# A change to a kernel

A Trainium2 kernel in Tile. Each change is traced through the code before it is run; then its result is given, and at the end why.

## The inputs

From the reference program:

~~~python
D_MODEL = 1024
BATCH = 1
SEQ = 256
DEPTH = 2
N_A = DEPTH // 2
N_B = DEPTH - N_A
MEM_LEN = 256
MEM_HEADS = 4
MEM_HEAD_DIM = D_MODEL // 8
MEM_WIDTH = MEM_HEADS * MEM_HEAD_DIM
CONV_DIM = D_MODEL
CONV_WIDTH = 3
FOX_HEADS = 8
FOX_HEAD_DIM = D_MODEL // FOX_HEADS
FOX_WIDTH = FOX_HEADS * FOX_HEAD_DIM
D_FF = ((8 * D_MODEL // 3 + 255) // 256) * 256
Q_BLOCK = 128
RMS_EPS = 1e-6
NEG_INF = float(np.finfo(np.float32).min)
DEPTH_2 = 1
N_DIFF_HEADS = 4
DIFF_HEAD_DIM = 64
DIFF_WIDTH = N_DIFF_HEADS * 2 * DIFF_HEAD_DIM
N_MLA_HEADS = 4
MLA_NOPE_DIM = 128
MLA_ROPE_DIM = 64
MLA_QK_DIM = MLA_NOPE_DIM + MLA_ROPE_DIM
MLA_V_DIM = 128
MLA_Q_RANK = 384
MLA_KV_RANK = 256
MLA_WIDTH = N_MLA_HEADS * MLA_V_DIM
MIX_WIDTH = DIFF_WIDTH + MLA_WIDTH
IN_WIDTH = 3 * DIFF_WIDTH + MLA_Q_RANK + MLA_KV_RANK + MLA_ROPE_DIM
IN_SPLITS = [DIFF_WIDTH, 2 * DIFF_WIDTH, 3 * DIFF_WIDTH,
             3 * DIFF_WIDTH + MLA_Q_RANK, 3 * DIFF_WIDTH + MLA_Q_RANK + MLA_KV_RANK]
def setup_inputs(seed=0):
    out = dict(first_inputs(seed))
    for name, value in second_inputs(seed + 1).items():
        if name != "x":
            out[name + "_2"] = value
    for name, value in third_inputs(seed + 2).items():
        if name != "x":
            out[name + "_3"] = value
    return out
def setup_inputs(seed=0):
    import zlib
    import numpy as np
    out = dict(_drawn_inputs(seed))
    spreads = {}
    factors = {'mem_norm': 7.947,
     'kv_norm': 4.986,
     'g_q_lat_2': 3.062,
     'rel_bias_3': 2.693,
     'norm_mix_w_3': 5.851,
     'norm_ffn_w_3': 12.444,
     'a_log_3': 3.061,
     'dt_bias_3': 8.0,
     'gdn_norm_w_3': 8.0,
     'q_norm_w_3': 8.0,
     'k_norm_w_3': 8.0,
     'router_b_3': 37.893,
     'b1_3': 23.916,
     'b2_3': 64.0}
    for name, (base, spread) in spreads.items():
        noise = np.random.default_rng([zlib.crc32(name.encode()), seed]).standard_normal(out[name].shape)
        drawn = base * np.exp(spread * noise) if base else spread * noise
        out[name] = __import__('jax').numpy.asarray(drawn.astype(out[name].dtype))
    for name, factor in factors.items():
        out[name] = (out[name] * factor).astype(out[name].dtype)
    return out
~~~

## The kernel

This version passes the check below. Parts that the changes do not touch are left out, as marked.

~~~python
import math
from contextlib import ExitStack
from itertools import chain
import numpy as np
import concourse.bacc as bacc
import concourse.bass as bass
import concourse.tile as tile
from concourse import mybir
from concourse.bass_utils import run_bass_kernel_spmd
F32 = mybir.dt.float32
F32R = mybir.dt.float32r
BF16 = mybir.dt.bfloat16
# ... lines 13 to 16 left out
T = 256
D = 1024
NF = 22
EPS = 1e-6
# ... lines 21 to 38 left out
def cat(units):
    u = list(units)
    if len(u) % 2:
        u.append(np.zeros((128, UNIT), np.float32))
# ... lines 43 to 45 left out
def staggered(gu, dn):
    o = []
    for j in range(NF + 1):
        if j < NF:
            o += [gu[j][:, :UNIT], gu[j][:, UNIT:]]
        if j:
            o.append(dn[j - 1])
# ... lines 53 to 66 left out
    o, at = {}, 0
# ... lines 68 to 87 left out
    for qb, at, n in ((0, 0, 128), (1, 128, 256)):
# ... lines 89 to 113 left out
    same = p[:, None] // 64 == p[None, :] // 64
# ... lines 115 to 130 left out
def levels():
    p, j = np.arange(128) % 64, np.arange(64)
    m = []
    for b in (1, 2, 4, 8, 16, 32):
        m.append((p[:, None] // (2 * b) == j[None, :] // (2 * b)) & (p[:, None] // b % 2 == 0)
# ... lines 136 to 153 left out
CONST2 = {n: CONST.pop(n) for n in ("rel", "cos", "sin", "rot")}
# ... lines 155 to 256 left out
class Norm:
    urgent = warm = False
    def __init__(s, net, x, weight=None, eps=D * EPS):
        s.net, s.x, s.weight, s.eps = net, x, weight, eps
    def sums(s, c):
        n = s.net
        if c == 0 and not s.urgent:
            s.sum = n.sp.tile([128, T], F32, name="ssum", tag="ssum", bufs=1)
        q = n.sp.tile([128, T], F32, name="sq", tag="sq", bufs=2) if s.urgent or c else s.sum
        n.nc.scalar.activation(q, s.x[:, c], AF.Square,
                               scale=1.0 if s.weight is None else s.weight[:, c:c + 1])
        if c and not s.urgent:
            n.nc.vector.tensor_add(s.sum, s.sum, q)
        if c == 7 or s.urgent:
            if c == 0 or not s.urgent:
                s.p = n.bank("ssq", (128, 256), "aux", 1)
            n.nc.tensor.matmul(s.p, n.c("ones")[:, :128], q if s.urgent else s.sum,
                               start=c == 0 or not s.urgent, stop=c == 7)
        if c == 7:
            s.rstd = n.cp.tile([128, T], F32, name="rstd", tag="rstd", bufs=2)
            s.exp = n.rsqrt(s.rstd, s.p, s.eps, math.sqrt(D), warm=s.warm)
class Gained(Norm):
    def __init__(s, net, x, gain, shift=None):
        super().__init__(net, x)
        s.gain, s.shift, s.urgent = gain, shift, shift is not None
        s.parts = [t[:, :, :T if shift is None else T + 2] for t in net.xparts()]
        if shift is not None:
            for i in range(2):
                hi, lo = (t[:, :, T + i] for t in s.parts)
                net.nc.vector.tensor_copy(hi, shift)
                net.nc.vector.tensor_sub(lo, shift, hi.bitcast(F32))
    def step(s, c):
        s.net.gain1(*s.parts, s.x, s.gain, c)
        s.sums(c)
class Modulated(Norm):
    urgent = warm = True
    def __init__(s, net, x, gain, mod, n, into):
        super().__init__(net, x)
        s.a, s.shift = net.modcols(gain, mod, n)
        s.xa = into
    def step(s, c):
        s.sums(c)
        s.net.nc.scalar.activation(s.xa[:, c], s.x[:, c], AF.Copy, scale=s.a[:, c:c + 1])
    def finish(s):
        nc, xa = s.net.nc, s.xa
        for c in range(8):
            nc.vector.tensor_mul(xa[:, c], xa[:, c], s.rstd)
            nc.scalar.activation(xa[:, c], xa[:, c], AF.Identity, bias=s.shift[:, c:c + 1])
            if c % 2 == 0:
                s.net.busy(xa[:, c], "acc0", 1)
class Renormed(Gained):
    def __init__(s, net, x, final, gain, mod, n):
        nc = net.nc
        a, shift = net.modcols(gain, mod, n)
        b, t = (net.cp.tile([128, 8], F32, name=f"re{i}", tag=f"re{i}") for i in range(2))
        nc.vector.tensor_mul(b, a, final)
        super().__init__(net, x, b, shift)
        s.weight = net.cp.tile([128, 8], F32, name="rew", tag="rew")
        v = net.cp.tile([128, 8], F32, name="rev", tag="rev")
        nc.vector.tensor_mul(v, final, final)
        nc.vector.tensor_scalar(v, v, EPS, None, op0=ALU.add)
        with net.tc.issue_after(net.primed.ins):
# ... lines 319 to 332 stand in the diff
        s.nc, s.tc, s.I, s.O = nc, tc, I, O
        E = ctx.enter_context
        s.cp = E(tc.tile_pool(name="cp", bufs=1))
        s.wp = E(tc.tile_pool(name="wp", bufs=1))
        s.xp = E(tc.tile_pool(name="xp", bufs=1))
        s.ps = E(tc.tile_pool(name="ps", bufs=1, space=PSUM))
        s.side = iter(())
        s.cut = 2
        s.mods = {}
        s.small = s.cp.tile([128, SMW], F32, name="small")
        nc.scalar.dma_start(s.small, I["small"])
    def pools(s, ctx, eb=2):
        s.EB = eb
        s.sp = ctx.enter_context(s.tc.tile_pool(name="sp", bufs=2))
        s.ap = ctx.enter_context(s.tc.tile_pool(name="ap", bufs=1))
    def sm(s, n):
        return s.small[:, SM[n][0]:SM[n][1]]
    def c(s, n):
        if n in CO:
            return s.const[:, CO[n][0]:CO[n][1]]
        o = CO2 if n in CO2 else CO3
# ... lines 354 to 357 left out
    def bank(s, name="mm", shape=(128, 512), tag="mm", bufs=3):
        return s.ps.tile(list(shape), F32, name=name, tag=tag, bufs=bufs)
# ... lines 360 to 371 left out
        w = s.wp.tile([128, 2 * UNIT], F32, name="raw", tag="raw", bufs=RAWS)
# ... lines 373 to 379 left out
    def parted(s, w):
        hi = s.wp.tile([128, UNIT], F32R, name="whi", tag="whi", bufs=5)
        lo = s.wp.tile([128, UNIT], F32R, name="wlo", tag="wlo", bufs=5)
        for i in range(s.cut):
            c = slice(i * UNIT // s.cut, (i + 1) * UNIT // s.cut)
            s.nc.scalar.activation(hi[:, c], w[:, c], AF.Copy)
            s.nc.vector.tensor_sub(lo[:, c], w[:, c], hi[:, c].bitcast(F32))
        return hi, lo
    def split(s, hi, lo, x):
        a = s.nc.scalar.activation(hi, x, AF.Copy)
        s.nc.vector.tensor_sub(lo, x, hi.bitcast(F32))
        return a
    def mm3(s, out, w, x, first, last):
        mm = s.nc.tensor.matmul
        mm(out, w[0], x[0], start=first, stop=False, skip_group_check=True)
        mm(out, w[0], x[1], start=False, stop=False, skip_group_check=True)
        mm(out, w[1], x[0], start=False, stop=last, skip_group_check=True)
    def xparts(s):
        return [s.xp.tile([128, 8, T + 2], F32R, name=n, tag="xg" + n[1], bufs=1) for n in ("xh", "xl")]
    def gain1(s, hi, lo, x, g, c):
        h = hi[:, c, :T]
        s.nc.scalar.activation(h, x[:, c], AF.Copy, scale=g[:, c:c + 1])
# ... lines 402 to 408 left out
    def rstd(s, x, n, chunks, scale=1.0, lhs=None, name="rstd", tables=False):
# ... lines 410 to 416 left out
        r = (s.cp if name == "rstd" else s.sp).tile([128, T], F32, name=name, tag=name, bufs=2)
        if tables:
            s.tables(LN_EXP, sq)
        exp = s.rsqrt(r, p, n * EPS, math.sqrt(n) * scale)
        if tables:
            s.tables(SILU, exp)
        return r
    def rsqrt(s, r, p, eps, scale, tag="n", warm=False):
        k = (scale / 2) ** (1 / 3)
        nc = s.nc
        t = s.sp.tile(list(r.shape), F32, name="nt", tag=tag + "t", bufs=1)
        y = s.sp.tile(list(r.shape), F32, name="ny", tag=tag + "y", bufs=1)
        busy = s.busy if warm else lambda a: None
        nc.scalar.activation(t, p, AF.Ln, bias=eps)
        busy(t)
        exp = nc.scalar.activation(y, t, AF.Exp, bias=math.log(k), scale=-0.5)
        busy(y)
        nc.vector.scalar_tensor_tensor(t, y, -1.0, y, op0=ALU.mult, op1=ALU.mult)
        busy(t)
        nc.vector.scalar_tensor_tensor(t, p, eps, t, op0=ALU.add, op1=ALU.mult)
        busy(t)
        nc.vector.scalar_tensor_tensor(r, t, 3 * k * k, y, op0=ALU.add, op1=ALU.mult)
        busy(r)
        return exp
    def busy(s, a, *bank):
        s.nc.tensor.matmul(s.bank("warm", (128, T), *bank), s.c("ones")[:, :128], a, start=True, stop=True)
    def tables(s, name, after=None):
# ... lines 444 to 446 left out
        else:
            with s.tc.issue_after(after.ins):
# ... lines 449 to 453 left out
    def ffn(s, nm, w, residual, start=None):
        nc = s.nc
        xg = nm.parts
        acc = s.acc()
        act = {}
        def up(j):
# ... lines 460 to 464 left out
            if j == 0 and start is None:
                s.projs([next(w), next(w)], xg, ps)
            else:
                for i in range(2):
                    s.projs([next(w)], xg, ps[i:i + 1])
            if j == 0:
                if start is not None:
                    start()
                s.early = nm.exp
                s.tables(SILU, nm.exp)
            a = s.sp.tile([128, T], F32, name="fa", tag="A")
            (g, _), (u, _) = ps
            b = s.sp.tile([128, T], F32, name="fb", tag="B")
            nc.vector.tensor_mul(a, g[:, :T], nm.rstd)
            if nm.shift is None:
                nc.scalar.activation(a, a, AF.Silu)
                nc.vector.tensor_mul(b, u, nm.rstd)
                nc.vector.tensor_mul(a, a, b)
            else:
                gc, uc = s.shifted(g), s.shifted(u)
                nc.scalar.activation(a, a, AF.Silu, bias=gc)
                nc.vector.tensor_mul(b, u[:, :T], nm.rstd)
                nc.vector.scalar_tensor_tensor(a, b, uc, a, op0=ALU.add, op1=ALU.mult)
            ah = s.sp.tile([128, T], F32R, name="fh", tag="C")
            al = s.sp.tile([128, T], F32R, name="fl", tag="D")
            last = s.split(ah, al, a)
            if j == NF - 1:
                s.tables(LN_EXP, last)
            act[j] = (ah, al)
        def down(j):
            d = next(w)
            for c in range(8):
                cs = slice(c * 128, c * 128 + 128)
                s.mm3(acc[c // 2][:, c % 2], (d[0][:, cs], d[1][:, cs]), act[j],
                      j == 0 and c % 2 == 0, j == NF - 1)
        for j in range(NF + 1):
# ... lines 501 to 504 left out
            next(s.side, None)
        for c in range(8):
            residual(c, acc[c // 2][:, c % 2])
    def shifted(s, p, scale=1.0):
        c = s.sp.tile([128, 1], F32, name="shc", tag="shc", bufs=4)[:p.shape[0]]
        s.nc.vector.tensor_scalar(c, p[:, T:T + 1], scale, None, op0=ALU.mult)
        return c
    def normed(s, nm, p, out, func=AF.Identity, scale=1.0, rows=slice(0, 128)):
        c = s.shifted(p[rows], scale)
        t = s.sp.tile([128, T], F32, name="nd", tag="nd")[rows]
        s.nc.vector.tensor_mul(t, p[rows, :T], nm.rstd[rows])
        return s.nc.scalar.activation(out, t, func, bias=c, scale=scale)
    def half_step(s, x, xn, then):
        def f(c, p):
            s.nc.vector.scalar_tensor_tensor(xn[:, c], p, 0.5, x[:, c], op0=ALU.mult, op1=ALU.add)
# ... lines 520 to 526 left out
    def gated_step(s, x, gate, xn, then):
        def f(c, p):
            s.nc.vector.scalar_tensor_tensor(xn[:, c], p, gate[:, c:c + 1], x[:, c], op0=ALU.mult,
                                             op1=ALU.add)
            then(c)
        return f
    def projs(s, us, xg, ps):
        for k in range(8):
            ks = slice(k * 128, k * 128 + 128)
            for w, (p, first) in zip(us, ps):
                s.mm3(p, (w[0][:, ks], w[1][:, ks]), (xg[0][:, k], xg[1][:, k]), first and k == 0, k == 7)
    def proj(s, w, xg, p, first=True):
        s.projs([w], xg, [(p, first)])
    def out_proj(s, w, ys, residual):
        acc = s.acc()
        for j, y in enumerate(ys):
            u = next(w)
            for c in range(8):
                cs = slice(c * 128, c * 128 + 128)
                s.mm3(acc[c // 2][:, c % 2], (u[0][:, cs], u[1][:, cs]), y,
# ... lines 547 to 557 left out
    def attend(s, h, logits, vs, out, scale=1.0, causal=True, rows=slice(0, 128), deep=2):
# ... lines 559 to 569 left out
        if scale != 1.0:
            nc.vector.tensor_scalar(m[:, 0:2], m[:, 0:2], scale, None, op0=ALU.mult)
        e = s.sp.tile([128, 2, 256], F32, name="e", tag="e", bufs=s.EB)
        for qb in range(2):
            nc.scalar.activation(e[:, qb, :ns[qb]], lg[:, qb, :ns[qb]], AF.Exp, bias=m[:, qb:qb + 1],
                                 scale=scale, accum_out=m[:, 2 + qb:3 + qb])
# ... lines 576 to 580 left out
    def weigh(s, h, e, vs, out, causal=True, rows=slice(0, 128), deep=2):
# ... lines 582 to 590 left out
        nc.scalar.activation(pT[:, 0], pt[:, 0], AF.Copy)
# ... lines 592 to 597 left out
    def memory_kv(s, mg, mr, mrc, w):
# ... lines 599 to 601 left out
        for h in range(4):
            p = s.bank("mkp", (128, 256))
            s.proj(next(w), mg, p)
            nc.vector.tensor_mul(mk[:, h], p, mr)
        pv = [s.bank(f"mvp{t}") for t in range(2)]
        for g in range(4):
            u = next(w)
# ... lines 609 to 620 left out
    def parts(s, n):
        t = s.ap.tile
        o = []
        for at, m, k in ((0, 8, "mg"), (8, n - 8, "y")):
# ... lines 625 to 628 left out
    def memory_attention(s, w, xg, r, mk, mv, out):
        for h in range(4):
            p = s.bank("qmp", (128, 256))
            s.proj(next(w), xg, p)
# ... lines 633 to 640 left out
    def block1(s, x, following):
        nc, I = s.nc, s.I
        def start():
            for c in range(8):
                nm.sums(c)
# ... lines 646 to 657 left out
        nm = gain("ffn_norm", 0)(x)
        for c in range(8):
            s.gain1(*nm.parts, x, nm.gain, c)
        mem = []
        def memory():
            ms = s.ap.tile([128, 8, T], F32, name="mem", tag="mem", bufs=1)
            for _ in range(WAIT):
# ... lines 665 to 668 left out
            mem.append(s.gained(ms, s.sm("mem_norm")))
            yield
            mr = s.rstd(ms, D, s.chunks(ms), name="mr", tables=True)
# ... lines 672 to 674 left out
        x, nm = ffn(x, nm, 0, gain("mix_norm", 0))
        mkv = [s.memory_kv(*mem, s.stream(f"wm{l}")) for l in range(2)]
        mk, mv = mkv[0]
        xg, r = nm.parts, nm.rstd
        w = s.stream("wain")
        y = s.parts(12)
# ... lines 681 to 685 left out
        cw = s.sm("conv3")
        for c in range(8):
            p = s.bank("up", (128, 256))
            s.proj(next(w), xg, p)
# ... lines 690 to 692 left out
            s.proj(next(w), xg, p)
# ... lines 694 to 696 left out
            v = s.sp.tile([128, T], F32, name="v", tag="C")
            nc.vector.tensor_scalar(v, cu[:, 0:T], cw[:, c:c + 1], None, op0=ALU.mult)
            for j in (1, 2):
                nc.vector.scalar_tensor_tensor(v, cu[:, j:j + T], cw[:, j * 8 + c:j * 8 + c + 1], v,
                                               op0=ALU.mult, op1=ALU.add)
            p = s.bank("bp", (128, 256))
            s.proj(next(w), xg, p)
# ... lines 704 to 707 left out
        nm = gain("ffn_norm", 1)(xn)
        s.out_proj(s.stream("waout"), y, s.full_step(x, xn, nm.step))
        x, nm = ffn(xn, nm, 1, gain("ffn_norm", 2))
# ... lines 711 to 717 left out
        rk = s.sp.tile([128, T], F32, name="rk", tag="r2", bufs=1)
        nc.vector.tensor_copy(rk, nm.rstd)
        x, nm = ffn(x, nm, 2, gain("mix_norm", 1))
        w = s.stream("wkvf")
        p = s.bank("fp", (128, 256))
        s.proj(next(w), kg, p)
        c16 = s.log_sigmoid_cumsum(p, rk)
        kk = s.ap.tile([128, 8, T], F32, name="kk", tag="mem", bufs=1)
        for h in range(8):
            p = s.bank("kp", (128, 256))
            s.proj(next(w), kg, p)
            nc.vector.tensor_mul(kk[:, h], p, rk)
        rkc = s.column(rk, "rkc")
        vv = s.ap.tile([128, 2, 1024], F32, name="vv", tag="vv", bufs=1)
        pv = s.acc()
        for k in range(8):
            u = next(w)
# ... lines 735 to 749 left out
        xg, r = nm.parts, nm.rstd
        w = s.stream("wbq")
        y = s.parts(12)
# ... lines 753 to 755 left out
        nc.vector.tensor_scalar(rq, c16, fs[0:16, 16:17], fs[0:16, 17:18], op0=ALU.mult, op1=ALU.add)
        for h in range(8):
            p = s.bank("qp", (128, 256))
            s.proj(next(w), xg, p)
# ... lines 760 to 762 left out
            nc.vector.tensor_scalar(lq, c16, fs[0:16, h:h + 1], fs[0:16, 8 + h:9 + h],
                                    op0=ALU.mult, op1=ALU.add)
# ... lines 765 to 776 left out
        nm = gain("ffn_norm", 3)(xn)
        s.out_proj(s.stream("wbout"), y, s.full_step(x, xn, nm.step))
        return ffn(xn, nm, 3, following)
    def log1p_exp(s, z, w, tags=("B", "C", "D")):
# ... lines 781 to 785 left out
        nc.vector.tensor_scalar(t, e, 2.0, None, op0=ALU.add)
# ... lines 787 to 790 left out
        for k in (13, 11, 9, 7, 5, 3):
            nc.vector.scalar_tensor_tensor(t, t, 1.0 / k, q, op0=ALU.add, op1=ALU.mult)
        nc.vector.tensor_scalar(t, t, 1.0, 2.0, op0=ALU.add, op1=ALU.mult)
        nc.vector.tensor_mul(t, t, e)
        return t
    def log_sigmoid_cumsum(s, p, r):
# ... lines 797 to 799 left out
        nc.vector.tensor_scalar(z, z, s.sm("bf")[0:16], None, op0=ALU.add)
# ... lines 801 to 803 left out
        nc.vector.tensor_tensor_scan(c, s.c("ones")[0:16], z, 0.0, op0=ALU.mult, op1=ALU.add)
        return c
    def conditions(s):
        nc = s.nc
        for name, c in (("wada", "c_2"), ("wmod", "c_3")):
            ca, t = s.cats[name]
            s.primed = nc.scalar.activation(t, s.sm(c), AF.Exp, scale=-1.0)
            nc.vector.tensor_scalar(t, t, 1.0, None, op0=ALU.add)
            nc.vector.reciprocal(t, t)
            nc.vector.tensor_mul(ca, t, s.sm(c))
    def modulation(s, name, bname):
# ... lines 815 to 817 left out
        for n in range(6):
            a = s.xp.tile([128, 1024], F32, name="macc", tag="macc", bufs=1)
            for k in range(8):
# ... lines 821 to 825 left out
                else:
                    nc.vector.scalar_tensor_tensor(a, w, ca[:, k:k + 1], a, op0=ALU.mult,
                                                   op1=ALU.add)
                if k == 7:
                    for h in range(2):
                        p = s.bank("modp", (128, 4, 128), "aux", 1)
                        for c in range(4):
                            cs = slice((4 * h + c) * 128, (4 * h + c) * 128 + 128)
                            nc.tensor.transpose(p[:, c], a[:, cs], s.c("ident"))
                        ns = slice(n * 8 + 4 * h, n * 8 + 4 * h + 4)
                        nc.vector.tensor_reduce(mod[:, ns], p, axis=AX.X, op=ALU.add)
# ... lines 837 to 843 left out
    def modcols(s, gain, mod, n):
        a = s.cp.tile([128, 8], F32, name="moda", tag="moda", bufs=2)
        s.nc.vector.scalar_tensor_tensor(a, mod[:, n * 8 + 8:n * 8 + 16], 1.0, gain, op0=ALU.add,
                                         op1=ALU.mult)
        return a, mod[:, n * 8:n * 8 + 8]
    def unit(s, w, nm, name):
        p = s.bank(name, (128, T + 2))
        s.proj(next(w), nm.parts, p)
        return p
    def turned(s, w, nm, out, name):
        t = s.sp.tile([128, T], F32, name=name, tag="C")
        s.normed(nm, s.unit(w, nm, name + "p"), t)
# ... lines 856 to 858 left out
        s.nc.scalar.activation(out, p, AF.Copy)
    def latent(s, w, n, nm, gain, name):
        nc = s.nc
        t = s.ap.tile([128, n, T], F32, name=name, tag=name)
        ps = [s.bank("latp", (128, T + 2)) for _ in range(n)]
        s.projs([next(w) for _ in range(n)], nm.parts, [(p, True) for p in ps])
        for c, p in enumerate(ps):
            s.normed(nm, p, t[:, c])
        r = s.rstd(t, n * 128, [t[:, c] for c in range(n)], name="lr")
# ... lines 868 to 873 left out
        return hi, lo
    def rope(s, out, x):
        nc = s.nc
        p = s.bank("rot", (128, 256))
        nc.tensor.matmul(p, s.c("rot"), x, start=True, stop=True)
        t = s.sp.tile([128, T], F32, name="rt", tag="B")
        nc.vector.tensor_mul(t, p, s.c("sin"))
        nc.vector.tensor_mul(out, x, s.c("cos"))
        nc.vector.tensor_add(out, out, t)
    def block2(s, nm, following):
        nc, I = s.nc, s.I
        mm = nc.tensor.matmul
        s.block_const("const2", COW2)
        mod = s.mods["wada"]
        w = s.stream("win2")
        ql = s.latent(w, 3, nm, s.sm("g_q_lat"), "ql")
        kl = s.latent(w, 2, nm, s.sm("g_kv_lat"), "kl")
        kr = s.sp.tile([128, T], F32, name="kr", tag="kr", bufs=1)
        s.normed(nm, s.unit(w, nm, "krp"), kr)
        kpe = s.sp.tile([128, T], F32, name="kpe", tag="kpe", bufs=1)
        s.rope(kpe, kr)
# ... lines 895 to 900 stand in the diff
        nc.vector.tensor_mul(lp[:, 0:1], lm[0:64, 0:1], lm[0:64, 1:2])
        nc.vector.tensor_mul(lp[:, 1:2], lm[0:64, 2:3], lm[0:64, 3:4])
        p = s.bank("lamp", (128, 2), "aux", 1)
        mm(p, s.c("ones")[0:64, 0:128], lp, start=True, stop=True)
        le = s.sp.tile([128, 4], F32, name="le", tag="le", bufs=1)
        nc.scalar.activation(le[:, 0:2], p, AF.Exp)
        nc.vector.tensor_sub(le[:, 2:3], le[:, 0:1], le[:, 1:2])
        lam = le[:, 3:4]
        init = 0.8 - 0.6 * math.exp(-0.3 * 0)
        nc.vector.tensor_scalar(lam, le[:, 2:3], init, None, op0=ALU.add)
        gd = s.sp.tile([128, 1], F32, name="gd", tag="gd", bufs=1)
        nc.vector.tensor_scalar(gd, s.sm("g_diff_out"), 1.0 - init, None, op0=ALU.mult)
        qn = s.ap.tile([128, 4, T], F32, name="qn", tag="qm", bufs=1)
        qp = s.ap.tile([128, 2, T], F32, name="qp", tag="qp", bufs=1)
        kn = s.ap.tile([128, 4, T], F32, name="kn", tag="mk", bufs=2)
        wq = list(s.stream("wqup"))
        for c in range(6):
            p = s.bank("qup", (128, 256))
            u = wq[c // 2]
            for k in range(3):
                cs = slice((c % 2) * 384 + k * 128, (c % 2) * 384 + k * 128 + 128)
                s.mm3(p, (u[0][:, cs], u[1][:, cs]), (ql[0][:, k], ql[1][:, k]), k == 0, k == 2)
            if c < 4:
                nc.scalar.activation(qn[:, c], p, AF.Copy)
            else:
                t = s.sp.tile([128, T], F32, name="qr", tag="D")
                nc.scalar.activation(t, p, AF.Copy)
                s.rope(qp[:, c - 4], t)
        wk = s.stream("wkvup")
        u = next(wk)
        for h in range(4):
            p = s.bank("kup", (128, 256))
            for k in range(2):
                cs = slice(h * 256 + k * 128, h * 256 + k * 128 + 128)
                s.mm3(p, (u[0][:, cs], u[1][:, cs]), (kl[0][:, k], kl[1][:, k]), k == 0, k == 1)
            nc.scalar.activation(kn[:, h], p, AF.Copy)
        u = next(wk)
# ... lines 938 to 947 left out
        y = s.parts(8)
        rel = s.c("rel")
        ns = (128, 256)
        at = (slice(0, 128), slice(128, 384))
        for h in range(4):
            qk = []
            for i in range(2):
                t = s.sp.tile([128, T], F32, name=f"dqk{i}", tag="AB"[i])
                s.normed(nm, s.unit(w, nm, "dqk"), t, scale=64 ** -0.5 if i == 0 else 1.0)
                qk.append(t)
            m = s.sp.tile([128, 16], F32, name="dm", tag="dm")
            es = []
            for i in range(2):
# ... lines 961 to 967 left out
                for qb in range(2):
                    j = 2 * i + qb
                    nc.vector.scalar_tensor_tensor(l[:, at[qb]], rel[:, at[qb]], 2.0 ** (-2.0 * (h + 1)),
                                                   lg[:, qb, :ns[qb]], op0=ALU.mult, op1=ALU.add)
                    nc.vector.tensor_reduce(m[:, j:j + 1], l[:, at[qb]], axis=AX.X, op=ALU.max,
                                            negate=True)
                    nc.scalar.activation(e[:, qb, :ns[qb]], l[:, at[qb]], AF.Exp, bias=m[:, j:j + 1],
                                         accum_out=m[:, 4 + j:5 + j])
                es.append(e)
# ... lines 977 to 984 left out
            def out(p, h=h):
                o = s.sp.tile([128, T], F32, name="do", tag="C")
                nc.vector.tensor_copy(o, p)
                r = s.rstd(o, 128, [o], name="dr")
# ... lines 989 to 1003 left out
        xn = s.new_x()
        nm = Gained(s, xn, *s.modcols(s.sm("g_ffn"), mod, 3))
        s.out_proj(s.stream("wout2"), y[:8], s.gated_step(x, mod[:, 16:24], xn, nm.step))
        x = xn
        ffn_norm, xn = nm, s.new_x()
        nm = []
        def step(c):
            if c == 0:
                nm.append(following(xn))
            nm[0].step(c)
        s.ffn(ffn_norm, s.stream("wf2"), s.gated_step(x, mod[:, 40:48], xn, step))
        return xn, nm[0]
    def deltanet(s, w, nm, between):
        nc = s.nc
        mm = nc.tensor.matmul
        ident, ones = s.c("ident"), s.c("ones")
        tile = lambda n, shape, tag=None: s.ap.tile([128] + list(shape), F32, name=n, tag=tag or n)
        half = (slice(0, 64), slice(64, 128))
        TH = [(t, h) for t in range(2) for h in range(4)]
        f8 = lambda a: a.rearrange("p a b -> p (a b)")
# ... lines 1024 to 1031 stand in the diff
        for t in range(2):
            nc.tensor.transpose(p[:, t], sr[:, t * 128:(t + 1) * 128], ident[0:16, 0:16])
        st = s.sp.tile([128, 2, 16], F32, name="st", tag="st", bufs=1)
        nc.vector.tensor_copy(st, p)
        s.st = st
        sm = s.sp.tile([128, 14, 8], F32, name="gsm", tag="gsm", bufs=1)
        v = lambda i: sm[:, i].rearrange("p (a b) -> p a b", a=2)
        beta, g, gc, gl, eg, dk, z, ea, rk, br, ebr, qs = (v(i) for i in range(12))
        nc.scalar.activation(beta, st[:, :, 0:4], AF.Exp, scale=-1.0)
        nc.vector.tensor_scalar(beta, beta, 1.0, None, op0=ALU.add)
        nc.vector.reciprocal(beta, beta)
        nc.vector.tensor_add(z, st[:, :, 4:8], s.sm("dt_bias")[:, None, :].to_broadcast([128, 2, 4]))
        l = s.log1p_exp(f8(z), ("ls0", "ls1", "ls2"))
        nc.vector.scalar_tensor_tensor(f8(g), f8(z), 0.0, l, op0=ALU.max, op1=ALU.add)
        nc.scalar.activation(ea[:, 0], s.sm("a_log"), AF.Exp)
        for t in range(2):
            nc.vector.scalar_tensor_tensor(g[:, t], g[:, t], -1.0, ea[:, 0], op0=ALU.mult, op1=ALU.mult)
        p = s.bank("gcp", (128, 4, 8), "aux", 1)
        same = s.c("same")
        for j, m in enumerate((s.c("tri"), same, same[:, 0:1].to_broadcast([128, 128]),
                               same[:, 64:65].to_broadcast([128, 128]))):
            mm(p[:, j], m, f8(g), start=True, stop=True)
        nc.vector.tensor_copy(f8(gc), p[:, 0])
        nc.vector.tensor_sub(f8(gl), p[:, 1], f8(gc))
        egl = s.sp.tile([128, 2, 8], F32, name="egl", tag="egl", bufs=1)
        nc.scalar.activation(egl, p[:, 2:4], AF.Exp)
        nc.scalar.activation(dk, gl, AF.Exp)
        nc.scalar.activation(eg, gc, AF.Exp)
        p = bank("dtp", "acc0")
        for t, h, i in blocks:
            r = half[i]
            mm(p[r, t, h], g[r, t, h:h + 1].to_broadcast([64, 64]), s.c("tri64")[r], start=True, stop=True)
        DT = tile("DT", (2, 4, 64))
        a8 = lambda a: a.rearrange("p a b c -> p (a b) c")
        nc.vector.tensor_sub(a8(DT), a8(p), f8(gc)[:, :, None].to_broadcast([128, 8, 64]))
        nc.vector.tensor_add(a8(DT), a8(DT), s.c("decm")[:, None, :].to_broadcast([128, 8, 64]))
# ... lines 1068 to 1081 stand in the diff
            p = s.bank(name, (128, 2, 4), "aux", 1)
            for h in range(4):
                q = s.sp.tile([128, T], F32, name="sq", tag="sq", bufs=2)
                nc.scalar.activation(q, x[:, h], AF.Square)
                for n in range(4):
                    t, i = divmod(n, 2)
                    mm(p[half[i], t, h:h + 1], q[:, n * 64:n * 64 + 64], ones[:, 0:1], start=True,
                       stop=True)
            return p
        ka, qa, kd = tile("ka", (4, T)), tile("qa", (4, T)), tile("kd", (2, 4, 128))
        for h in range(4):
# ... lines 1093 to 1099 stand in the diff
        nc.vector.tensor_mul(dk, dk, rk)
        bp = bank("brp", "acc1")
        for t, h, i in blocks:
            r = half[i]
            mm(bp[r, t, h], br[r, t, h:h + 1].to_broadcast([64, 64]), ident[r, r], start=True, stop=True)
        p = bank("klp", "acc2")
        for t, h, i in blocks:
            ks = ka[:, h, t * 128 + i * 64:t * 128 + i * 64 + 64]
            mm(p[half[i], t, h], ks, ks, start=True, stop=True)
        nc.vector.tensor_mul(a8(DT), a8(DT), f8(rk)[:, :, None].to_broadcast([128, 8, 64]))
        LT, S, TT, Y = (tile(n, (2, 4, 64)) for n in ("LT", "S", "TT", "Y"))
        nc.vector.tensor_mul(LT, DT, bp)
        nc.vector.tensor_mul(LT, LT, p)
        lev = lambda b: s.lev[:, None, b * 64:(b + 1) * 64].to_broadcast([128, 8, 64])
        nc.vector.scalar_tensor_tensor(a8(S), a8(LT), -1.0, lev(0), op0=ALU.mult, op1=ALU.mult)
        nc.vector.tensor_add(a8(S), a8(S), s.c("id64")[:, None, :].to_broadcast([128, 8, 64]))
        BB, SB, YB = (s.ap.tile([128, 2, 4, 128], F32, name=n, tag=t)
                      for n, t in (("BB", "vb"), ("SB", "u"), ("YB", "o")))
        for x in (BB, SB, YB):
            for i in range(2):
                nc.gpsimd.memset(x[half[i], :, :, half[1 - i]], 0.0)
        def diagonal(x, y):
            for i in range(2):
                nc.scalar.activation(x[half[i], :, half[i]], y[half[i]], AF.Copy)
# ... lines 1124 to 1128 left out
        for t in range(2):
            diagonal(SB[:, t], S[:, t])
            nc.scalar.activation(TT[:, t], quad("s1p", f"acc{t}", SB[:, t], lambda h: s.c("id64")),
                                 AF.Copy)
        for b in range(1, 5):
# ... lines 1134 to 1137 left out
            for t in range(2):
                p = quad("yp", f"acc{t}", BB[:, t], lambda h: TT[:, t, h])
                nc.scalar.activation(Y[:, t], p, AF.Copy)
                diagonal(YB[:, t], p)
                p = quad("dtp", f"acc{t}", SB[:, t], lambda h: Y[:, t, h])
                nc.vector.tensor_sub(TT[:, t], TT[:, t], p)
                p = quad("dsp", f"acc{2 + t}", YB[:, t], lambda h: S[:, t, h])
                nc.vector.tensor_sub(S[:, t], S[:, t], p)
                if b < 4:
                    diagonal(SB[:, t], S[:, t])
        fst, snd = ([slice(64 * i + o, 64 * i + o + 32) for i in range(2)] for o in (0, 32))
        a, b = slice(0, 32), slice(32, 64)
        p = s.bank("yp", (128, 2, 4, 32), "acc0", 1)
        for t, h, i in blocks:
            mm(p[snd[i], t, h], LT[fst[i], t, h, b], TT[fst[i], t, h, a], start=True, stop=True)
        nc.scalar.activation(Y[snd[0], :, :, a], p[snd[0]], AF.Copy)
        nc.vector.tensor_copy(Y[snd[1], :, :, a], p[snd[1]])
        p = s.bank("dsp", (128, 2, 4, 32), "acc2", 1)
        for t, h, i in blocks:
            mm(p[fst[i], t, h], Y[snd[i], t, h, a], S[snd[i], t, h, b], start=True, stop=True)
        nc.scalar.activation(S[fst[0], :, :, b], p[fst[0]], AF.Copy, scale=-1.0)
        nc.vector.tensor_scalar(S[fst[1], :, :, b], p[fst[1]], -1.0, None, op0=ALU.mult)
        for t in range(2):
            p = s.bank("ktp", (128, 4, 128), "aux", 1)
            for h in range(4):
# ... lines 1163 to 1169 stand in the diff
        nc.vector.tensor_copy(qs, p)
        AT = tile("AT", (2, 4, 64))
        p = bank("kqp", "aux")
        for t, h, i in blocks:
            c = slice(t * 128 + i * 64, t * 128 + i * 64 + 64)
            mm(p[half[i], t, h], ka[:, h, c], qa[:, h, c], start=True, stop=True)
        nc.vector.tensor_mul(AT, DT, p)
        zs = s.xp.tile([128, 4, T], F32, name="zs", tag="macc", bufs=1)
        for h in range(4):
            p = s.unit(w, nm, "zp")
            with s.tc.issue_after(last.ins):
                sl = s.normed(nm, p, zs[:, h], AF.Silu)
        R, u, o = (tile(n, (2, 4, 128)) for n in ("R", "u", "o"))
        for h in range(4):
            va = s.sp.tile([128, T], F32, name="va", tag="A")
            sl = conv(va, 8 + h)
            p = s.bank("vtp", (128, 2, 128), "aux", 1)
            for t in range(2):
                nc.tensor.transpose(p[:, t], va[:, t * 128:(t + 1) * 128], ident)
            for t in range(2):
                nc.scalar.activation(R[:, t, h], p[:, t], AF.Copy, scale=beta[:, t, h:h + 1])
        s.tables(LN_EXP, sl)
        state = None
        for n in range(4):
            t, i = divmod(n, 2)
            r = half[i]
            cs = slice(n * 64, n * 64 + 64)
            if state is not None:
                p = s.bank("xp", (128, 4, 128), "acc0", 1)
                for h in range(4):
                    mm(p[r, h], ka[:, h, cs], state[:, h], start=True, stop=True)
                e = s.sp.tile([128, 4, 128], F32, name="kst", tag="kst", bufs=1)
                for h in range(4):
                    nc.scalar.activation(e[r, h], p[r, h], AF.Copy, scale=ebr[r, t, h:h + 1])
# ... lines 1204 to 1207 left out
            nc.scalar.activation(u[r, t], p[r], AF.Copy)
            if n < 3:
# ... lines 1210 to 1216 left out
                else:
                    for h in range(4):
                        nc.vector.scalar_tensor_tensor(new[:, h], state[:, h],
                                                       egl[:, i, t * 4 + h:t * 4 + h + 1], p[:, h],
                                                       op0=ALU.mult, op1=ALU.add)
            if state is not None:
                p = s.bank("o1p", (128, 4, 128), "acc3", 1)
                for h in range(4):
                    mm(p[r, h], qa[:, h, cs], state[:, h], start=True, stop=True)
                for h in range(4):
                    nc.scalar.activation(o[r, t, h], p[r, h], AF.Copy, scale=eg[r, t, h:h + 1])
# ... lines 1228 to 1230 left out
            if state is None:
                nc.scalar.activation(o[r, t], p[r], AF.Copy)
# ... lines 1233 to 1239 left out
        nc.vector.scalar_tensor_tensor(so, qs, EPS * 128 * 128, so, op0=ALU.mult, op1=ALU.add)
        f = v(13)
        s.rsqrt(f, so, EPS * EPS * 128 * 128, math.sqrt(128), "s")
        for t, h in TH:
            nc.scalar.activation(o[:, t, h], o[:, t, h], AF.Copy, scale=f[:, t, h:h + 1])
# ... lines 1245 to 1247 left out
        for h in range(4):
# ... lines 1249 to 1255 left out
            y.append((hi[:, h], lo[:, h]))
        return y
    def sparse_attention(s, w, nm):
        nc = s.nc
        mm = nc.tensor.matmul
# ... lines 1261 to 1268 left out
        def qk(cs):
            for c in cs:
                s.normed(nm, s.unit(w, nm, "qkp"), x[:, c])
        qk(range(4))
        ki = s.sp.tile([128, T], F32, name="ki", tag="ki", bufs=1)
        s.normed(nm, s.unit(w, nm, "kip"), ki)
# ... lines 1275 to 1277 left out
        for c in range(4):
            qi = s.sp.tile([128, T], F32, name="qi", tag="D")
            s.normed(nm, s.unit(w, nm, "qip"), qi)
            for a in range(2):
# ... lines 1282 to 1288 left out
                for qb in range(2):
# ... lines 1290 to 1294 left out
                    else:
                        nc.vector.scalar_tensor_tensor(score[:, qb, :n], r[:, qb, :n], wi[:, qb, h:h + 1],
                                                       score[:, qb, :n], op0=ALU.mult, op1=ALU.add)
# ... lines 1298 to 1312 left out
        s.rsqrt(rn, p, 64 * EPS, 8.0)
# ... lines 1314 to 1335 left out
                for qb in range(2):
                    n = ns[qb]
                    o = 128 * (1 - qb)
                    mm(p[:, qb, :n], x[hs, h // 2, qb * 128:qb * 128 + 128], x[hs, 4 + h // 2, :n],
                       start=True, stop=False)
                    mm(p[:, qb, :n], s.c("flip"), hk[:, o:o + n], start=False, stop=True)
                for qb in range(2):
                    n = ns[qb]
                    nc.vector.tensor_add(p[:, qb, :n], p[:, qb, :n], score[:, qb, :n])
            def out(p, h=h):
                hs = slice((h % 2) * 64, (h % 2) * 64 + 64)
                s.split(hi[hs, h // 2], lo[hs, h // 2], p)
            s.attend(h, logits, lambda kc, h=h: v[:, kc, h * 64:(h + 1) * 64], out,
                     rows=slice((h % 2) * 64, (h % 2) * 64 + 64), deep=4)
        return [(hi[:, c], lo[:, c]) for c in range(4)]
    def mixer3(s, nm):
        nc, I = s.nc, s.I
        s.block_const("const3", COW3)
        s.lev = s.ap.tile([128, 384], BF16, name="lev", tag="lev")
        nc.scalar.dma_start(s.lev, I["levels"])
        s.onehot = s.ap.tile([32, 512], F32, name="onehot")
# ... lines 1357 to 1365 stand in the diff
        xn, h = s.new_x(), s.xp.tile([128, 8, T], F32, name="h", tag="xgl", bufs=1)
        nm = Modulated(s, xn, s.sm("norm_ffn"), mod, 3, h)
        s.rb = s.cp.tile([128, 32], F32, name="rb")
        p = s.bank("rbp", (128, 32))
        for k in range(8):
            nc.tensor.matmul(p, nm.shift[:, k:k + 1].to_broadcast([128, 128]), rw[:, k], start=k == 0,
                             stop=k == 7)
        nc.vector.tensor_add(s.rb, p, s.sm("router_b"))
        nm.lg = None
        def step(c):
            nm.step(c)
            if c == 0:
                nm.lg = s.bank("lgt", (32, 256))
            nc.tensor.matmul(nm.lg, rw[:, c], h[:, c], start=c == 0, stop=c == 7)
        s.out_proj(s.stream("wout3"), ya + yb, s.gated_step(x, mod[:, 16:24], xn, step))
        return xn, nm
    def moe(s, x, nm, ctx):
        nc, I = s.nc, s.I
        mm = nc.tensor.matmul
        mod = s.mods["wmod"]
        mp = ctx.enter_context(s.tc.tile_pool(name="mp", bufs=1))
        s.sp = mp
# ... lines 1388 to 1390 left out
        iota, before, eye = cm[:, 0:128], cm[:, 128:256], cm[0:64, 256:288]
        lt = mp.tile([32, 256], F32, name="lt")
        nc.vector.tensor_mul(lt, nm.lg, nm.rstd[0:32])
# ... lines 1394 to 1407 left out
        nc.vector.tensor_reduce(sc[:, 0:2], gt, axis=AX.X, op=ALU.add)
        for t in range(2):
            nc.vector.tensor_tensor_scan(pre[:, t], s.c("ones")[:, :32], eq[:, t], sc[:, t:t + 1],
                                         op0=ALU.mult, op1=ALU.add)
# ... lines 1412 to 1417 left out
        nc.vector.scalar_tensor_tensor(pos, pp, 1.0, sel, op0=ALU.add, op1=ALU.mult)
        nc.vector.tensor_scalar(pos, pos, -1.0, None, op0=ALU.add)
# ... lines 1420 to 1423 left out
        for t in range(2):
            for i in range(2):
# ... lines 1426 to 1428 left out
                cs = slice(i * 512, i * 512 + 512)
                s.split(hh[:, t, cs], hl[:, t, cs], p.rearrange("p a b -> p (a b)"))
        for t in range(2):
            nc.vector.tensor_scalar(sc[:, 2 + t:3 + t], m8[:, t, 0:1], -1.0, None, op0=ALU.mult)
            nc.scalar.activation(ex[:, t], l[:, t], AF.Exp, bias=sc[:, 2 + t:3 + t])
# ... lines 1434 to 1442 left out
        def gather(g):
# ... lines 1444 to 1448 left out
            xg = [mp.tile([128, 8, 2, 128], F32R, name="gx", tag="gx", bufs=3) for _ in range(2)]
            for k in range(8):
# ... lines 1451 to 1454 left out
                for a in range(2):
                    nc.scalar.activation(xg[a][:, k], p[:, :, a * 128:(a + 1) * 128], AF.Copy)
                yield
            Gf = G.bitcast(F32)
            for a in range(2):
# ... lines 1460 to 1464 left out
                nc.scalar.activation(q, p, AF.Copy)
# ... lines 1466 to 1470 left out
                nc.vector.tensor_reduce(q, p, axis=AX.X, op=ALU.add)
# ... lines 1472 to 1475 left out
        def up(e, side):
            p = [s.ps.tile([128, 512], F32, name=f"p1{i}", tag=f"acc{i}") for i in range(4)]
            x = X[e]
            for k in range(8):
                for i, u in enumerate(s.units(I["wmoe1"][e * 8 + k])):
# ... lines 1481 to 1484 left out
                    next(side, None)
# ... lines 1486 to 1489 left out
        def activate(e, p):
            b = mp.tile([128, 1024], F32, name="ml", tag="ml", bufs=1)
            for n in range(2):
# ... lines 1493 to 1495 left out
                nc.scalar.activation(a, a, AF.Silu, scale=ALPHA)
                nc.vector.tensor_scalar(b[:, ns], p[2 + n], 7.0, -7.0, op0=ALU.min, op1=ALU.max)
                nc.vector.scalar_tensor_tensor(b[:, ns], b[:, ns], 1.0, a, op0=ALU.add, op1=ALU.mult)
            A[e] = b
        def turn(e):
            b = A.pop(e)
# ... lines 1502 to 1504 left out
            for n in range(2):
# ... lines 1506 to 1510 left out
                nc.scalar.activation(th[:, h4], p, AF.Copy, scale=1.0 / ALPHA)
# ... lines 1512 to 1514 left out
        def down(e, between):
            th, tlo = A.pop(e)
            p = [s.bank(f"p2{i}") for i in range(2)]
            for k in range(8):
                if k == MID:
                    between()
                if k % 2 == 0:
                    us = s.units(I["wmoe2"][e * 4 + k // 2])
                u = next(us)
# ... lines 1524 to 1529 left out
            gs = GS.pop(e)
            for n in range(2):
                ns = slice(n * 512, n * 512 + 512)
                nc.scalar.activation(yh[:, ns], p[n], AF.Copy, scale=gs)
# ... lines 1534 to 1537 left out
        def combine(g):
            if g == 15:
                for c in range(8):
                    nc.vector.scalar_tensor_tensor(acc[:, c], acc[:, c], g2(c), x[:, c], op0=ALU.mult,
                                                   op1=ALU.add)
            for c2 in range(4):
                p = s.bank("cbp", (128, 2, 256), *(("aux", 1) if g < 15 else (f"acc{c2}", 1)))
                for c in range(2):
                    cs = slice((2 * c2 + c) * 128, (2 * c2 + c) * 128 + 128)
                    for i, (a, q) in enumerate((a, q) for a in range(2) for q in range(2)):
                        mm(p[:, c], Y[2 * g + a][q][:, cs], GT[2 * g + a], start=i == 0, stop=i == 3)
# ... lines 1549 to 1552 left out
                for c in range(2):
                    nc.vector.scalar_tensor_tensor(o[:, c], p[:, c], g2(2 * c2 + c), o[:, c], op0=ALU.mult,
                                                   op1=ALU.add)
                nc.sync.dma_start(s.O["out"][:, 2 * c2:2 * c2 + 2], o)
        for _ in gather(0):
# ... lines 1558 to 1561 left out
        s.tables(SILU, nc.scalar.activation(b1, r, AF.Copy))
# ... lines 1563 to 1573 left out
        for c2 in range(4):
            p = s.bank("b2p", (128, 2, 256), "aux", 1)
            for c in range(2):
                cs = slice((2 * c2 + c) * 128, (2 * c2 + c) * 128 + 128)
                mm(p[:, c], b2[:, cs], gT, start=True, stop=True)
            nc.scalar.activation(acc[:, 2 * c2:2 * c2 + 2], p, AF.Copy)
        n = s.most(mp, sel)
        for e in range(33):
            side = []
            if e:
                side.append(turn(e - 1))
            if e % 2 and e < 31:
                side.append(gather(e // 2 + 1))
# ... lines 1587 to 1591 left out
            for _ in side:
# ... lines 1593 to 1610 left out
    def overflow(s, mp, n, acc, pos, gate, hh, hl, iota, g2):
        nc, I = s.nc, s.I
        mm = nc.tensor.matmul
# ... lines 1614 to 1620 left out
        with s.tc.If(n > 128):
            with s.tc.For_i(0, 32) as e:
# ... lines 1623 to 1625 left out
                for t in range(2):
                    nc.vector.tensor_scalar(c4[:, t:t + 1], c4[:, t:t + 1], -128.0, None, op0=ALU.add)
# ... lines 1628 to 1664 left out
                for i in range(2):
# ... lines 1666 to 1669 left out
                    nc.scalar.activation(c, a, AF.Sigmoid, scale=ALPHA)
                    nc.vector.tensor_scalar(b[:, ns], p[2 + i], 7.0, -7.0, op0=ALU.min, op1=ALU.max)
                    nc.vector.scalar_tensor_tensor(b[:, ns], b[:, ns], 1.0, a, op0=ALU.add, op1=ALU.mult)
# ... lines 1673 to 1682 left out
                for c in range(8):
                    q = s.bank("yo", (128, 256), "aux", 1)
                    mm(q, y[:, c * 128:(c + 1) * 128], GT, start=True, stop=True)
                    nc.vector.scalar_tensor_tensor(acc[:, c], q, g2(c), acc[:, c], op0=ALU.mult,
                                                   op1=ALU.add)
            nc.sync.dma_start(s.O["out"], acc)
def build(nc, tc, I, O):
    with ExitStack() as ctx:
# ... lines 1691 to 1693 left out
        cold = n.cp.tile([128, T], F32, name="cold", tag="rstd", bufs=2)
        nc.vector.memset(cold, 0.0)
        for _ in range(8):
            nc.tensor.matmul(n.bank("warm", (128, T)), cold[:, 0:128], cold, start=True, stop=True)
        n.head = n.wp.tile([128, 2 * UNIT], F32, name="raw", tag="raw", bufs=RAWS)
# ... lines 1699 to 1723 left out
    I = {k: nc.dram_tensor(k, v.shape, mybir.dt.from_np(v.dtype), kind="ExternalInput").ap()
         for k, v in L.items()}
# ... lines 1726 to 1732 left out
~~~

## The check

Each version is built for the chip and then run in the instruction-level simulator with its race detector on. The run must end, and the outputs must be finite and agree with the reference within bounds. A version can fail by a data race, a semaphore race, a deadlock, NaN or inf, wrong values, a read of memory that it has not written, or a refusal by the build. The simulator fills memory that was never written with NaN and refuses most reads of bytes that still belong to an earlier tile. Tile gives a tile its slot at its first write; tiles of one tag take their slots in the order in which the code first writes them, while other ready work may be reordered; a deadlock over slots is found when the kernel is built.

## Change 1, to the kernel above

~~~diff
--- before.py
+++ after.py
@@ -319,14 +319,16 @@
             net.rsqrt(t, v, 0.0, 1.0, "s")
         nc.vector.tensor_mul(s.weight, t, v)
         s.final, s.eps = final, D * EPS * EPS
+    def statistics(s):
+        s.yn = Norm(s.net, s.x)
+        for c in range(8):
+            s.yn.sums(c)
+        return s.yn.exp
     def renormed(s):
-        n = Norm(s.net, s.x)
-        for c in range(8):
-            n.sums(c)
         y = s.net.new_x()
         for c in range(8):
             s.net.nc.vector.scalar_tensor_tensor(y[:, c], s.x[:, c], s.final[:, c:c + 1],
-                                                 n.rstd, op0=ALU.mult, op1=ALU.mult)
+                                                 s.yn.rstd, op0=ALU.mult, op1=ALU.mult)
         return y
 class Net:
     def __init__(s, nc, tc, ctx, I, O):
@@ -895,6 +897,7 @@
         dv = s.ap.tile([128, 2, 512], F32, name="dv", tag="mv", bufs=2)
         for h in range(4):
             s.turned(w, nm, dv[:, :, h * 128:h * 128 + 128], "dv")
+        nm.statistics()
         x = nm.renormed()
         lp = s.sp.tile([64, 2], F32, name="lp", tag="lp", bufs=1)
         lm = s.sm("lam")
@@ -1024,8 +1027,9 @@
         blocks = [(t, h, i) for t, h in TH for i in range(2)]
         def bank(name, tag, w=64):
             return s.bank(name, (128, 2, 4, w), tag, 1)
-        p, *early = (s.bank(n, (128, T + 2)) for n in ("sp", "cvp", "cvp"))
-        s.projs([next(w) for _ in range(3)], nm.parts, [(a, True) for a in (p, *early)])
+        p = s.unit(w, nm, "sp")
+        early = [s.bank("cvp", (128, T + 2)) for _ in range(2)]
+        s.projs([next(w) for _ in range(2)], nm.parts, [(a, True) for a in early])
         sr = s.sp.tile([16, T], F32, name="sr", tag="sr", bufs=1)
         s.normed(nm, p, sr, rows=slice(0, 16))
         p = s.bank("spt", (128, 2, 16), "aux", 1)
@@ -1068,14 +1072,25 @@
         last = nc.scalar.activation(DT, DT, AF.Exp)
         s.tables(SILU, last)
         cw = s.sm("conv4")
+        cs = s.sp.tile([128, 48], F32, name="cs", tag="cs", bufs=1)
+        late = s.sp.tile([128, 12, 3], F32, name="late", tag="late", bufs=1)
+        nc.vector.tensor_copy(cs[:, 0:12], cw[:, 0:12])
+        for k in range(12, 48, 12):
+            nc.vector.tensor_add(cs[:, k:k + 12], cs[:, k - 12:k], cw[:, k:k + 12])
+        for i in range(3):
+            nc.vector.tensor_copy(late[:, :, i], cs[:, 24 - 12 * i:36 - 12 * i])
         def conv(out, c):
-            p = s.sp.tile([128, T], F32, name="cv", tag="C")
-            s.normed(nm, early.pop(0) if early else s.unit(w, nm, "cvp"), p)
-            nc.scalar.activation(out, p, AF.Copy, scale=cw[:, 36 + c:37 + c])
+            p = early.pop(0) if early else s.unit(w, nm, "cvp")
+            b, sh = s.shifted(p, cs[:, 36 + c:37 + c]), s.shifted(p, -1.0)
+            t = s.sp.tile([128, T], F32, name="cv", tag="C")
+            nc.vector.tensor_mul(t, p[:, :T], nm.rstd)
+            nc.scalar.activation(out, t, AF.Identity, scale=cw[:, 36 + c:37 + c], bias=b)
             for d in (1, 2, 3):
                 k = (3 - d) * 12 + c
-                nc.vector.scalar_tensor_tensor(out[:, d:], p[:, :T - d], cw[:, k:k + 1], out[:, d:],
+                nc.vector.scalar_tensor_tensor(out[:, d:], t[:, :T - d], cw[:, k:k + 1], out[:, d:],
                                                op0=ALU.mult, op1=ALU.add)
+            nc.vector.scalar_tensor_tensor(out[:, 0:3], late[:, c], sh, out[:, 0:3], op0=ALU.mult,
+                                           op1=ALU.add)
             with s.tc.issue_after(last.ins):
                 return nc.scalar.activation(out, out, AF.Silu)
         def sums(x, name):
@@ -1093,7 +1108,10 @@
             sl = conv(ka[:, h], 4 + h)
         s.tables(LN_EXP, sl)
         p = sums(ka, "k2")
-        last = s.rsqrt(rk, p, EPS, 1.0, "s")
+        with s.tc.issue_after(sl.ins):
+            exp = between()
+        with s.tc.issue_after(exp.ins):
+            last = s.rsqrt(rk, p, EPS, 1.0, "s")
         s.tables(SILU, last)
         nc.vector.tensor_mul(br, beta, rk)
         nc.vector.tensor_mul(ebr, eg, br)
@@ -1163,7 +1181,6 @@
                 nc.tensor.transpose(p[:, h], ka[:, h, t * 128:(t + 1) * 128], ident)
             for h in range(4):
                 nc.scalar.activation(kd[:, t, h], p[:, h], AF.Copy, scale=dk[:, t, h:h + 1])
-        between()
         for h in range(4):
             conv(qa[:, h], h)
         p = sums(qa, "q2")
@@ -1357,9 +1374,8 @@
         nc.scalar.dma_start(s.onehot, I["onehot"])
         mod = s.mods["wmod"]
         w = s.stream("win3")
-        xs = []
-        ya = s.deltanet(w, nm, lambda: xs.append(nm.renormed()))
-        x, = xs
+        ya = s.deltanet(w, nm, nm.statistics)
+        x = nm.renormed()
         yb = s.sparse_attention(w, nm)
         rw = s.ap.tile([128, 8, 32], F32, name="rw")
         nc.scalar.dma_start(rw, I["router"])
~~~

### Trace

1. The diff, hunk by hunk.
 - `Renormed`: `statistics` builds `s.yn = Norm(s.net, s.x)`, runs eight `sums`, returns `s.yn.exp`. `renormed` only scales by `s.yn.rstd`. Tags: `ssum`(1), `sq`(2), PSUM `aux`(1), `nt`/`ny`(1 each), `rstd`(2).
 - block2: `nm.statistics()` before `nm.renormed()`.
 - deltanet start: unit "sp" is projected alone, then two "cvp" together; tag `mm`(3).
 - conv: new tiles `cs` [128,48] and `late` [128,12,3]; the shift moves into a bias plus a three-column correction; `shc`(4), `C`.
 - After `p = sums(ka, "k2")`: `exp = between()` issued after `sl`, and `rsqrt(rk, p, ...)` issued after `exp`.
 - The later `between()` is removed.
 - mixer3: passes `nm.statistics`, and calls `x = nm.renormed()` after deltanet.

2. block2. Does anyone read `s.yn` before it exists? `nm.statistics()` stands directly above `x = nm.renormed()`. At c=7 `s.rstd` is made and filled by `n.rsqrt`, then eight vector ops read it. The object is the same `nm`, so the name resolves. The instructions are those of the old body in the old order.

3. Projections at the start of deltanet. `s.unit(w, nm, "sp")` takes one `mm` bank, and the two `cvp` banks take the other two: 3 of 3. `w` yields sp, cvp, cvp in the same order as before, and each bank gets its own `start` matmul at k=0. Shape (128, 258) fp32 is 1032 bytes, inside a 2 KiB bank. Between there and the first conv, the printed banks are `aux` and `acc0`, not `mm`. The third conv's unit takes the slot of "sp", whose readers are in `s.normed(nm, p, sr, rows=slice(0, 16))`, traced earlier. Nothing is stuck here.

4. Arithmetic of conv. The old value is sum over d of w[3-d]·(t[j-d] + c), for j ≥ d. `cs[:, 36+c]` = w0+w1+w2+w3 after k = 12, 24, 36, so the bias is c times the full sum. Column 0 should have only w3, so w0+w1+w2 = `cs[24+c]` must be removed; `late[:, :, 0]` copies `cs[:, 24:36]`. Column 1 must lose w0+w1, and i=1 gives `cs[:, 12:24]`. Column 2 must lose w0, and i=2 gives `cs[:, 0:12]`. `sh` is -c, so `late[:, c]·sh + out[:, 0:3]` is exact algebra. The values agree.

5. Does a rebinding of `cs` break the closure? deltanet later says `cs = slice(n * 64, n * 64 + 64)`, and conv reads `cs` at call time. The last call is `sl = conv(va, 8 + h)`, above that loop, so among printed lines conv always sees the tile. Inside conv, `b`, `t`, `p`, `sh` and `k` are local, and `c` is a parameter.

6. Operand legality in conv. `tensor_scalar(c, p[:, T:T + 1], scale, ...)` has one PSUM tensor and an SBUF [128,1] pointer scalar. The Trainium skill's PSUM page limits VectorE to one PSUM tensor input, and pointer scalars do not count. The ACTIVATE with scale and bias pointers is func(scale·in + bias), the form the code needs. Two `shc` tiles per conv out of four slots, each read in that same conv, leave a full conv of slack. The new tiles are 192 and 144 bytes per partition, a small growth.

7. Order of `last`. During the ka convs, `last` is the `DT` exponential, already traced. Afterwards it is the value returned by `rsqrt`. Each conv's Silu waits on an earlier ACT instruction, so no edge points forward.

8. The new place of `between()`. Which tiles are live? `sums` says `p = s.bank(name, (128, 2, 4), "aux", 1)` and then `mm(p[half[i], t, h:h + 1], ...)` 32 times: h 0..3, n 0..3. So "k2" takes the sole `aux` slot at its first matmul. Its printed readers are in `s.rsqrt(rk, p, EPS, 1.0, "s")`: ACT `activation(t, p, AF.Ln, ...)` and DVE `scalar_tensor_tensor(t, p, eps, t, ...)`. Both are traced after `between()`.

9. What does `between()` need? It is `nm.statistics`. `yn` is a plain `Norm`, so `urgent` is False. c=0 writes `ssum`; c=1..7 square into `sq` and add. At c=7: `s.p = n.bank("ssq", (128, 256), "aux", 1)`, then the matmul with `n.c("ones")` writes it. The tag is again `aux` with bufs=1, from the same pool `s.ps`. This write needs the slot that "k2" holds.

10. Could the scheduler release "k2" first by running `rsqrt(rk, ...)` early? The line `with s.tc.issue_after(exp.ins):` wraps that rsqrt, and `exp` is the Exp inside the rsqrt on "ssq". The edge applies to each instruction traced on ACT, so the Ln reading "k2" stands behind that Exp. The Exp reads `t` from the Ln that reads "ssq", and that Ln needs the ssq matmul. The cycle is:
 - ssq matmul waits for the `aux` slot;
 - the slot waits for the Ln reading "k2";
 - that Ln waits for `exp` of ssq;
 - `exp` waits for the Ln of ssq, hence for the ssq matmul.

11. Could "ssq" be given the slot before "k2"? First writes of one tag go in code order, and the 32 "k2" matmuls are traced before `between()`. Nor can a second slot help: both calls give bufs 1. In the old place `between()` came after the loop of "ktp" transposes and copies on `aux`, with no `aux` tile printed as pending over it, so that order could drain. The cycle is present on every schedule.

12. Remaining: `rstd`(2) holds `nm.rstd` through deltanet and sparse_attention, and `yn.rstd` until `x = nm.renormed()` after deltanet. Printed `rstd` calls there use names such as "lr" or "dr", which go to `sp`. The next `rstd` tile is Modulated's, first written in the out_proj after `yb`, when both earlier tiles have had their last reads traced. `x = nm.renormed()` after deltanet reads `yn.rstd`, written by `statistics`, and precedes `gated_step(x, ...)`.

13. Weighing. The conv algebra, closure, projection banks and `rstd` lifetimes hold. The one fault is the single `aux` bank claimed by "ssq" while "k2" is unread, with the explicit issue edge forbidding the only read order that would free it. It is met while slots are assigned at build, ahead of any simulated value. The forecast is that the build finds a deadlock.

Verdict before the run: it deadlocks (chance of passing: 3 in 100).

### Result

The version deadlocked.

~~~text
DeadlockException: Deadlock detected!
Tile ssq_18192 (needed by I-18193, InstMatmult from kernel.py::273) is waiting for a slot of tag 'aux' of pool 'ps' (bufs=1); all of that tag's slots are held by k2_18144.
Tile cvp_18940 (needed by I-18949, InstMatmult from kernel.py::396) is waiting for a slot of tag 'mm' of pool 'ps' (bufs=3); all of that tag's slots are held by cvp_18891, zp_18813, zp_18849.
Tile nd_18846 (needed by I-18847, InstTensorTensor from kernel.py::517) is waiting for a slot of tag 'nd' (without tag= or offset=, a tile's tag is its name) of pool 'sp' (bufs=2); all of that tag's slots are held by nd_18772, nd_18810.
Tile shc_18922 (needed by I-18923, InstTensorScalarPtr from kernel.py::512) is waiting for a slot of tag 'shc' (without tag= or offset=, a tile's tag is its name) of pool 'sp' (bufs=4); all of that tag's slots are held by shc_18770, shc_18808, shc_18844, shc_18882.
Tile whi_19393 (needed by I-19395, InstActivation from kernel.py::387) is waiting for a slot of tag 'whi' (without tag= or offset=, a tile's tag is its name) of pool 'wp' (bufs=5); all of that tag's slots are held by whi_18943, whi_18992, whi_19043, whi_19319, whi_19357.
Tile raw_19775 (needed by I-19776, InstDMACopy from kernel.py::375) is waiting for a slot of tag 'raw' (without tag= or offset=, a tile's tag is its name) of pool 'wp' (bufs=4); all of that tag's slots are held by raw_19355, raw_19429, raw_19508, raw_19616.
If the tiles on a line above must be live at the same time, raise bufs= for their tag or give some of them another tag.
  line 1743, in kernel: with tile.TileContext(nc) as tc:
~~~

## Trying a fix

Steps 8 to 11 found this. ssq_18192, wanted by the matmul I-18193, lacks the one aux slot, held by k2_18144, whose Ln the issue_after(exp.ins) edge puts behind ssq's own Exp. The repair must write and read ssq before k2's first matmul, keeping both rsqrts between the table loads.

~~~diff
--- before.py
+++ after.py
@@ -1108,7 +1108,7 @@
             sl = conv(ka[:, h], 4 + h)
         s.tables(LN_EXP, sl)
-        p = sums(ka, "k2")
         with s.tc.issue_after(sl.ins):
             exp = between()
+        p = sums(ka, "k2")
         with s.tc.issue_after(exp.ins):
             last = s.rsqrt(rk, p, EPS, 1.0, "s")
~~~

Now ssq takes aux first, and its Ln and vector read release it without needing k2. Then k2 is written, and its Ln behind exp is a forward edge. The sq tiles follow the same new order, and the two rsqrts use different scratch tags. No tile is added. The waits on mm, nd, shc, whi and raw should drain as followers of the blocked last. A residual risk is a fault in conv that the deadlock hid. Chance of passing: 88 in 100.

The patched version passed the check.

The run confirms that with `between()` above `p = sums(ka, "k2")` the build finishes and the check passes; the patched version was not run on a chip. The patch cures the fault for the check and keeps the rest of the change, both issue edges included. It reverses one order: k2's matmuls now wait until ssq has been read. The try's "must" is too strong, because this is not the only repair: the message names another tag, and the cycle also needs the `issue_after(exp.ins)` edge. The waits on the other tags went too, so following the blocked `last` fits them.

## Why change 1 failed

The deciding rule, that tiles of one tag are first written in code order, is Tile's; the single `aux` slot and the `issue_after` edge stand in the code. An issue edge between readers must therefore agree with the order in which the tiles take the slot. Before the change the rk rsqrt carried no edge to the statistics, and `between()` came later, so k2 could be read first.

On a chip. The build stops while the instructions are being ordered, so no program exists and nothing reaches a chip.

The trace in hindsight. The forecast was right, and by the real cause: the run of the patched version bears out the cycle in steps 8 to 11. Step 8 is false in "32 times: h 0..3, n 0..3": 4 × 4 gives 16 matmuls, and step 11 repeats "the 32 "k2" matmuls". Step 12 is false in "Printed `rstd` calls there use names such as "lr" or "dr"": those stand in `latent` and `block2`; no `s.rstd` call is printed in `deltanet` or `sparse_attention`. Neither touches the finding. The patched version keeps the conv algebra, projection banks and `rstd` lifetimes, so those doubts close for the simulator.

To carry over. When a tile is first written while earlier tiles hold all the slots of its tag, check that the remaining uses of at least one holder do not wait on the newcomer, whether through data, through another slot or through an `issue_after` edge. With one slot, that holder is the only one.
